# A change to a kernel

A Trainium2 kernel in raw Bass. Each change is traced through the code before it is run; then its result is given, and at the end why.

## The inputs

From the reference program:

~~~python
D_MODEL = 2048
BATCH = 1
SEQ = 256
DEPTH = 1
HEAD_DIM = 128
SB_HEADS = 8
DSA_HEADS = 8
IDX_HEADS = 16
IDX_DIM = 64
TOPK_MAX = 256
D_FF = 5632
CONV_WIDTH = 3
Q_BLOCK = 128
ROPE_THETA = 10000.0
NORM_EPS = 1e-6
N_MOD = 6
SB_WIDTH = SB_HEADS * HEAD_DIM
DSA_WIDTH = DSA_HEADS * HEAD_DIM
IDX_Q_WIDTH = IDX_HEADS * IDX_DIM
IN_SPLIT_SIZES = (SB_WIDTH, SB_WIDTH, SB_WIDTH, DSA_WIDTH, DSA_WIDTH, DSA_WIDTH,
                  IDX_Q_WIDTH, IDX_DIM, IDX_HEADS, D_MODEL, D_MODEL)
IN_WIDTH = 3 * SB_WIDTH + 3 * DSA_WIDTH + IDX_Q_WIDTH + IDX_DIM + IDX_HEADS + 2 * D_MODEL
N_META = 16
CONV_W = D_MODEL // 2
N_CONV_GROUPS = 16
CONV_K = 3
RWKV_W = D_MODEL // 2
HEAD_N = 64
N_RWKV_HEADS = RWKV_W // HEAD_N
DECAY_LORA = 96
AAA_LORA = 96
GATE_LORA = 256
FFN_K = 3
RMS_EPS = 1e-6
GN_EPS = 64e-5
DECAY_SCALE = math.exp(-0.5)
CONV_COLS = 3 * CONV_W
RWKV_COLS = 3 * RWKV_W + DECAY_LORA + AAA_LORA + GATE_LORA
IN_COLS = CONV_COLS + RWKV_COLS
def setup_inputs(seed=0):
    out = dict(first_inputs(seed))
    for name, value in second_inputs(seed + 1).items():
        if name != "x":
            out[name + "_2"] = value
    return out
def setup_inputs(seed=0):
    import zlib
    import numpy as np
    out = dict(_drawn_inputs(seed))
    spreads = {}
    factors = {'conv_b': 4.674,
     'w_decay_up_2': 8.0,
     'a_up_2': 3.4,
     'k_k_2': 8.0,
     'ln_x_w_2': 2.995,
     'ln_x_b_2': 7.735}
    for name, (base, spread) in spreads.items():
        noise = np.random.default_rng([zlib.crc32(name.encode()), seed]).standard_normal(out[name].shape)
        drawn = base * np.exp(spread * noise) if base else spread * noise
        out[name] = jnp.asarray(drawn.astype(out[name].dtype))
    for name, factor in factors.items():
        out[name] = (out[name] * factor).astype(out[name].dtype)
    return out
~~~

## The kernel

This version passes the check below. Parts that the changes do not touch are left out, as marked.

~~~python
import math
from contextlib import ExitStack
import numpy as np
import concourse.bass as bass
from concourse import mybir
F32 = mybir.dt.float32
F32R = mybir.dt.float32r
I32 = mybir.dt.int32
ACT = mybir.ActivationFunctionType
ALU = mybir.AluOpType
AX = mybir.AxisListType.X
P = 128
# ... lines 13 to 15 left out
T = 256
META = 16
# ... lines 18 to 25 left out
KH = KD // 2
# ... lines 27 to 36 left out
MIX_AT = META - HALO
CONV_AT = MIX_AT - HALO
NMIX = NT - MIX_AT
# ... lines 40 to 46 left out
BIG = 1e30
C = 64
NG = 5
MID = C // 2
# ... lines 51 to 73 left out
CONSTS = [("ident", P), ("tri", P), ("heads", P), ("past", 384), ("seen", 384), ("invf", 2), ("sign", 2), ("pick", 30),
          ("causal", P), ("first", C), ("first_turned", C), ("halves", C)] + [(f"level{b}", C) for b in LEVELS]
# ... lines 76 to 84 left out
CROSSED = ("up", "rkv", "up2")
# ... lines 86 to 92 left out
    at, where = 0, {}
# ... lines 94 to 98 left out
    count, before = [0] * NSLOT, {}
    for name, iters, units, slots, dmas in STREAM:
        before[name] = list(count)
# ... lines 102 to 105 left out
    count, before = 0, {}
    for name, iters, units, _, _ in STREAM:
        before[name] = count
# ... lines 109 to 114 left out
class Steps:
# ... lines 116 to 132 left out
    def mark(self, ins):
        self.n += 1
        ins.then_inc(self.sem, 1)
    def wait(self):
        self.eng.wait_ge(self.sem, self.base + self.i * self.per + self.n)
    def __call__(self, ins):
        self.mark(ins)
# ... lines 140 to 152 left out
def build(nc, A, out):
    before, unit0 = landed_before(), units_before()
    with ExitStack() as ctx:
# ... lines 156 to 164 left out
        bank = ctx.enter_context(nc.psum_tensor("bank", [P, 8, 512], F32))
# ... lines 166 to 216 left out
        def const(name):
            lo, hi = cw[name]
            return consts[:, lo:hi]
# ... lines 220 to 283 left out
        nm_ready, w1_done, w1_ready, tt_done, tt_ready, g_done, g_ready, tok_done, tok_ready = (
            sem(n) for n in ("nm_ready", "w1_done", "w1_ready", "tt_done", "tt_ready", "g_done", "g_ready", "tok_done", "tok_ready"))
        xl_done, xl_ready, um_done, um_ready, q_done, q_ready, r2_done, r2_ready, s_half, s_sum, hop_done, h_ready, y_done, y_read = (
            sem(n) for n in ("xl_done", "xl_ready", "um_done", "um_ready", "q_done", "q_ready", "r2_done", "r2_ready", "s_half",
                             "s_sum", "hop_done", "h_ready", "y_done", "y_read"))
# ... lines 289 to 303 left out
        def round_half(phase, u, i, h, n=SLOT):
# ... lines 305 to 308 left out
            nc.scalar.activation(half_of(whi, u, h, n), ring[:, u % PLAN[phase][3], h * n // 2:(h + 1) * n // 2], ACT.Copy)\
# ... lines 310 to 341 left out
        def round_x(phase, u, i, srcs):
# ... lines 343 to 347 left out
            for src in srcs:
                n = src.shape[-1]
                last = nc.scalar.activation(xhi[:, u % 2, at:at + n], src, ACT.Copy)
# ... lines 351 to 395 left out
        past, seen = const("past"), const("seen")
# ... lines 397 to 416 left out
        tiles = work[:, 0:7 * KW * NT].rearrange("p (k t) -> p k t", k=7 * KW)
        R_AT, K_AT, V_AT, A_AT = KW, 2 * KW, 3 * KW, 6 * KW
        B_AT = 5 * KW
        NL0, NL1, KL0, KL1, XA, tB, tK, tV, G0, G1, TT0, TT1 = carve(
            (8, P), (8, P), (8, P), (8, P), (8, P), (512,), (512,), (512,), (8, C), (8, C), (8, C), (8, C), of=mats)
        NLs, KLs, Gs, TTs = (NL0, NL1), (KL0, KL1), (G0, G1), (TT0, TT1)
        W1, NM0, NM1, UM, QT, R2, yM, H1, Ep, rkr, Hg = carve(
            (8, C), (8, C), (8, C), (8, P), (2, 4, C), (2, 4, C), (8, C), (KW, C), (2, T), (2, NT),
            (NG - 2, 2, C), of=spare)
        raM, bM, kM, vM = carve((8, 2, C), (8, C), (8, C), (8, C), of=ring[:, 0:2, :].rearrange("p a n -> p (a n)"))
        NMs = (NM0, NM1)
        NL_meta, TT_meta, G_meta = carve((8, P), (8, C), (8, C), of=ring[:, 2, :])
        NM_meta, = carve((8, C), of=ring[:, 3, :])
        def NL(g):
            return NLs[g % 2] if g else NL_meta
        def TT(g):
            return TTs[g % 2] if g else TT_meta
        def GG(g):
            return Gs[g % 2] if g else G_meta
        def NM(n):
            return NMs[n % 2] if n else NM_meta
        mixT, tok_squares = tiles[:, 2 * KW:4 * KW, :], tiles[:, 4 * KW:6 * KW, :]
        first_inverse = tiles[:, 4 * KW, 0:T]
        spare_const = consts[:, cw["past"][0]:cw["seen"][1]]
        per_token, per_token2 = spare_const[:, 0:NT], spare_const[:, NT:2 * NT]
        zt = bs
        halves_of_p = [slice(0, C), slice(C, P)]
        def combos(g):
            if g == 0:
# ... lines 446 to 451 stand in the diff
            return l if g == 0 else META_LEVELS - 1 + (len(LEVELS) - 1) * (g - 1) + l
        def hop_at(g, n):
            return 1 + (NG - 2) * (g - 1) + n
        def levels(g):
            return META_LEVELS if g == 0 else len(LEVELS)
        def bonus_bank(g, p):
            return 5 + 2 * p if g == 1 else 3 + p
        def pairs_of(at, g):
            return slice(at + 2 * (g - 1), at + 2 * g)
        def by_slot(x, s):
            return x.rearrange("p a (b s t) -> p a b s t", b=2, s=2)[:, :, :, s, :]
        def of_head(m, h):
            return m.rearrange("p (q h) t -> p q h t", h=2)[:, :, h, :]
        def pick_heads(j):
            return const("pick")[:, 14 - 2 * j:14 - 2 * j + RH]
        def all8(x):
            return x.rearrange("p a t -> p (a t)")
# ... lines 469 to 477 left out
        def _(sp):
# ... lines 479 to 573 left out
            free[0] = free[1] = (tok_done, 4)
# ... lines 575 to 598 left out
        def square_tiles(n, ks, src, ready=None):
# ... lines 600 to 626 left out
        def hand_act(n, shift=None, before_last=None):
            m = handed["act"]
            handed["act"] += 1
            for k in range(KD):
# ... lines 631 to 633 left out
                if shift is None:
                    ins = nc.scalar.activation(hhi[:, k, 0:n], hT[:, k, 0:n], ACT.Copy)
                else:
                    ins = nc.scalar.activation(hhi[:, k, 0:n], hT[:, k, 0:n], ACT.Identity, bias=shift[:, k:k + 1])
                ins.then_inc(h_hi, 1)
# ... lines 639 to 649 left out
        def _(pe):
# ... lines 651 to 673 left out
            def halves(quarter, k=KH):
                return range(quarter % 2 * (k // 2), (quarter % 2 + 1) * (k // 2))
            def project(phase, n, i, token_major, dst, between=None):
                for quarter in range(4):
# ... lines 678 to 682 left out
                    for t in range(2):
                        tt = slice(t * P, (t + 1) * P)
                        for k in halves(quarter):
                            kk_ = half * KH + k
                            to, start, stop = bank[:, dst, t * T:(t + 1) * T], kk_ == 0 and t == 0, half == 1 and k == KH - 1
# ... lines 688 to 691 left out
                            last = threefold(to, a, b, start, stop)
# ... lines 693 to 707 left out
            def sb_sums(i):
                for e in range(2):
                    pe.wait_ge(sp_done, i * 2 + (e - 1))
                    sp_ = s_e[:, e, :]
                    nc.tensor.matmul(bank[:, 6 + e, 0:T], const("tri"), sp_[:, 0:T], start=True, stop=False)
                    nc.tensor.matmul(bank[:, 6 + e, P:T], ones[:], sp_[:, T:384], start=False, stop=True)
                    nc.tensor.matmul(bank[:, 6 + e, T:384], const("tri"), sp_[:, T:384], start=True, stop=True)\
# ... lines 715 to 760 left out
            for s in range(4):
                pe.wait_ge(*qi_free[s])
                for quarter in range(4):
# ... lines 764 to 766 left out
                    for t in range(2):
                        for k in halves(quarter):
# ... lines 769 to 775 left out
                if s == 0:
                    sb_values(4)
                    pe.wait_ge(wi_copied, 1)
                    for t in range(2):
                        last = nc.tensor.transpose(bank[:, 4, t * IDX_HEADS:(t + 1) * IDX_HEADS], head_weights[:, t * P:(t + 1) * P],
                                                   const("ident")[0:IDX_HEADS, 0:IDX_HEADS])
# ... lines 782 to 790 left out
            def dsa_turns(i):
                for e in range(2):
                    pe.wait_ge(probs_done, i * 2 + (e - 1))
                    for n in range(3):
                        last = nc.tensor.transpose(bank[:, 6 + e, n * P:(n + 1) * P], s_c[:, e, n * P:(n + 1) * P],
                                                   const("ident"))
# ... lines 797 to 822 left out
            def merge(i):
# ... lines 824 to 827 left out
                for quarter in range(4):
# ... lines 829 to 831 left out
                    for t in range(2):
                        for k in halves(quarter):
# ... lines 834 to 841 left out
                for s, b in enumerate((OUT_A, OUT_B)):
# ... lines 843 to 845 left out
                    for h in range(2):
# ... lines 847 to 850 left out
                        for t in range(2):
                            for k in halves(h):
# ... lines 853 to 857 left out
            def quarter_of_pair(phase, s, u, quarter, i, rhs, width, free, wide=False):
# ... lines 859 to 872 left out
                if by_tile:
                    for k in halves(quarter):
# ... lines 875 to 877 left out
                else:
                    for t in range(2):
                        if quarter == 0 and t:
                            free(2 * s + 1)
                        for k in halves(quarter):
# ... lines 883 to 921 left out
            def turn_res(quarter):
# ... lines 923 to 926 left out
                for b in range(2):
                    for n in range(4):
                        t, f = quarter // 2, 4 * (quarter % 2 * 2 + b) + n
                        last = nc.tensor.transpose(bank[:, 6 + b, n * P:(n + 1) * P], x1[:, f, t * P:(t + 1) * P], const("ident"))
# ... lines 931 to 986 left out
            def beside_conv2(k):
# ... lines 988 to 1005 left out
                if 24 <= k < 24 + KW:
# ... lines 1007 to 1012 left out
                    for e in range(2):
                        last = nc.tensor.matmul(bank[e * RN:(e + 1) * RN, 6 + j % 2, 0:NT],
                                                const("ident")[0:RH, 2 * j + e:2 * j + e + 1].to_broadcast([RH, RN]), per_head,
# ... lines 1016 to 1026 left out
            rows = halves_of_p
            def mm(out_ap, a, b, start=True, stop=True):
                return nc.tensor.matmul(out_ap, a, b, start=start, stop=stop, skip_group_check=True)
            def stationary(src, pad, i, e, a, g):
                return pad[rows[e], i, :] if g == 0 else tiles[rows[e], src + i, a:a + C]
            def both(i, e, a, g):
                if g == 0:
                    return raM[rows[e], i, :, :].rearrange("p a t -> p (a t)")
                return tiles[rows[e], R_AT + i:A_AT + i + 1:A_AT - R_AT, a:a + C]
            def gram_nb(g, b0=3):
                for j, i, c, e, s, a in combos(g):
                    o = bank[rows[s], b0 + j % 2, j // 2 * P:(j // 2 + 1) * P]
                    if g:
                        o = o.rearrange("p (a t) -> p a t", a=2)
                    last = mm(o, stationary(B_AT, bM, i, e, a, g), both(i, e, a, g))
                last.then_inc(nb_done, 1)
            def gram_kb(g, b0=3):
                for j, i, c, e, s, a in combos(g):
                    o = bank[rows[s], b0 + j % 2, j // 2 * P:(j // 2 + 1) * P]
                    if g:
                        o = o.rearrange("p (a t) -> p a t", a=2)
                    last = mm(o, stationary(K_AT, kM, i, e, a, g), both(i, e, a, g))
                last.then_inc(kb_done, 1)
            def gram_nt(g, b0):
# ... lines 1051 to 1082 stand in the diff
            def qt(g):
                pe.wait_ge(um_ready, 2 * g + 2)
                pe.wait_ge(y_read, g)
                for j, i, c, e, s, a in combos(g):
                    last = mm(bank[rows[e], 6 + s, head_cols(j // 2)], UM[rows[s], j, C:P], tB[rows[s], head_cols(j)])
                last.then_inc(q_done, 1)
            def r2(g):
                for j, i, c, e, s, a in combos(g):
                    last = mm(bank[rows[e], 3 + s, head_cols(j // 2)], UM[rows[s], j, C:P], NL(g)[rows[s], j, 0:C])
                last.then_inc(r2_done, 1)
            def outer(g, j, i, c, e, s, start):
                p = i if g == 0 else 2 * c + j // 4
                o = bank[rows[e], 5, head_cols(p)]
                mm(o, tK[rows[s], head_cols(j)], tV[rows[s], head_cols(j)], start=start, stop=False)
                return mm(o, tB[rows[s], head_cols(j)], UM[rows[s], j, 0:C], start=False)
            def own(g, j, e, s, start):
                o = bank[rows[e], 6 + (s if g else 0), head_cols(j // 2 if g else j)]
                mm(o, tV[rows[s], head_cols(j)], KLs[g % 2][rows[s], j, 0:C], start=start, stop=False)
                return mm(o, UM[rows[s], j, 0:C], NL(g)[rows[s], j, 0:C], start=False)
            def sums(g):
                pe.wait_ge(um_ready, 2 * g + 2)
                if g == 0:
                    for j, i, c, e, s, a in combos(g):
                        last = outer(g, j, i, c, e, s, j == 0)
                    last.then_inc(s_sum, 1)
                    for j, i, c, e, s, a in combos(g):
# ... lines 1109 to 1112 left out
                for half in range(2):
                    if half:
                        pe.wait_ge(s_half, g)
                    at = [x for x in combos(g) if x[4] == half and x[2] < NG - 2]
                    rest = [x for x in combos(g) if x[4] != half]
# ... lines 1118 to 1123 left out
            def state(g, c, i, e):
                return H1[rows[e], i, :] if c == 0 else Hg[rows[e], c - 1, i % 2, :]
            def hop(g, n):
# ... lines 1127 to 1132 left out
                for j, i, c, e, s, a in combos(g):
                    if c == n:
                        last = mm(bank[rows[e], 5, head_cols(2 * c + j // 4)], QT[rows[e], s, j // 2, :], state(g, c, i, e), start=False)
                last.then_inc(hop_done, 1)
            def carried(g):
                pe.wait_ge(r2_ready, g)
                pe.wait_ge(h_ready, hop_at(g, NG - 2))
                for j, i, c, e, s, a in combos(g):
                    last = mm(bank[rows[e], 6 + s, head_cols(j // 2)], state(g, c, i, e), R2[rows[e], s, j // 2, :], start=False)
                last.then_inc(y_done, 1)
            def bonus(g):
                if g > 1:
                    pe.wait_ge(tt_set, g + 1)
                    pe.wait_ge(tok_ready, 4 * g)
                for p in range(2):
                    last = nc.tensor.matmul(bank[:, bonus_bank(g, p), 0:NT], const("heads"), rkr[:, p, :], start=True, stop=True)
                last.then_inc(bonus_done, 1)
            def widen(g, l):
                n = level_at(g, l)
                pe.wait_ge(nm_ready, n + 1)
                if l == 0:
                    pe.wait_ge(tt_set, g + 1)
# ... lines 1155 to 1161 stand in the diff
                pe.wait_ge(w1_ready, n + 1)
                if l == 0:
                    pe.wait_ge(g_set, g + 1)
                else:
# ... lines 1166 to 1188 stand in the diff
                        pe.wait_ge((b_copied, c_copied, x_read)[q // 2], i * 2 + (q % 2 - 1))
                    elif q < 4:
                        pe.wait_ge(evac["lora"], q + 1)
                    else:
                        pe.wait_ge(evac["rkv"], 2 * KW + q + 1)
                for s in range(3):
                    pair_of_tiles("conv2", s, i, hx[:, :, :, CONV_AT:NT], NCONV, conv_bank, between=lambda quarter: beside_conv2(12 * i + 4 * s + quarter))
            phase_end(pe, 15, meet=False)
            widen(0, 0)
            pe.wait_ge(kb_ready, 1)
            deepen(0, 0)
            pe.wait_ge(x_read, KW)
            to_tokens(0, 5, B_AT, bM)
            pe.wait_ge(nb_ready, 1)
            to_tokens(0, 6, K_AT, kM)
            widen(0, 1)
            pe.wait_ge(exps_done, 1)
            to_tokens(0, 7, V_AT, vM)
            pe.wait_ge(tok_ready, 1)
            to_tokens(0, 5, A_AT, raM[:, :, 1, :])
# ... lines 1209 to 1215 left out
            pe.wait_ge(tok_ready, 4)
# ... lines 1217 to 1219 left out
            def after(g):
                if g == NG - 1:
                    pe.wait_ge(tok_ready, 4 * g + 4)
# ... lines 1223 to 1225 left out
            for g in range(1, NG):
# ... lines 1227 to 1238 left out
                widen(g, 2)
                sums(h)
                deepen(g, 2)
                if h:
                    pe.wait_ge(r2_ready, h)
                if more:
                    pe.wait_ge(feat_done, n + 1)
                    gram_nb(n)
                if h:
                    hop(h, 0)
                widen(g, 3)
                if more:
                    pe.wait_ge(nb_ready, n + 1)
                    gram_kb(n)
                deepen(g, 3)
                if h:
                    hop(h, 1)
                if more:
                    pe.wait_ge(kb_ready, n + 1)
                    gram_nt(n, 3)
                widen(g, 4)
                tokens_b(g)
                tokens_k(g)
                if h:
                    hop(h, 2)
                deepen(g, 4)
                tokens_v(g)
                tokens_a(g)
                if h:
                    carried(h)
                if more:
                    bonus(n)
            gup = ring[:, 3, 0:2 * W].rearrange("p (k n) -> p k n", k=2)
            def gates(js):
                for j in js:
                    if j >= 3:
                        pe.wait_ge(centred, j - 2)
                    products(bank[:, j % 3, 0:NMIX], [(gup[:, k, j * P:(j + 1) * P], gd[:, k, MIX_AT:NT]) for k in range(2)])\
                        .then_inc(gate_tiles, 1)
            def means(js, at=0):
                for j in js:
                    pe.wait_ge(gate_copied, j + 1)
                    nc.tensor.matmul(bank[:, at + j % 3, 0:NMIX], const("heads"), y_tail[:, j, :], start=True, stop=True)\
                        .then_inc(mean_raw, 1)
            h = NG - 1
            after(h)
            um(h)
            pe.wait_ge(lora_landed, 48)
            gates(range(3))
            qt(h)
            r2(h)
            pe.wait_ge(y_read, NG - 1)
# ... lines 1291 to 1306 left out
            for j in range(KW):
                for e in range(2):
                    last = nc.tensor.matmul(bank[e * RN:(e + 1) * RN, j, 0:NMIX],
                                            const("ident")[0:RH, 2 * j + e:2 * j + e + 1].to_broadcast([RH, RN]), y_heads,
# ... lines 1311 to 1348 left out
        def _(act):
# ... lines 1350 to 1366 left out
            for k in range(KD):
                if k:
                    round_unit("ga", k, 0)
                if k == 2:
                    act.wait_ge(c_ready, 1)
                    for n in range(2):
                        nc.scalar.activation(c_chunk[n], c_all[:, n * LATE:(n + 1) * LATE], ACT.Copy).then_inc(c_ready, 1)
# ... lines 1374 to 1395 left out
            def attended(i, o_sem, yT):
                act.wait_ge(o_sem, i * 2)
                nc.scalar.activation(tile(yT, i * 2 - 2), bank[:, 3, 0:T], ACT.Copy)
                nc.scalar.activation(tile(yT, i * 2 - 1), bank[:, 3, T:2 * T], ACT.Copy).then_inc(o_read, 1)
# ... lines 1400 to 1409 left out
            def sb(i, last):
# ... lines 1411 to 1417 left out
                nc.scalar.activation(qT[:].rearrange("p a t -> p (a t)"), bank[:, 0, :], ACT.Copy).then_inc(q_read, 1)
# ... lines 1419 to 1426 left out
                nc.scalar.activation(kT[:].rearrange("p a t -> p (a t)"), bank[:, 1, :], ACT.Copy).then_inc(k_read, 1)
# ... lines 1428 to 1436 left out
                nc.scalar.activation(vS[:].rearrange("p a t -> p (a t)"), bank[:, 2, :], ACT.Copy).then_inc(v_read, 1)
# ... lines 1438 to 1464 left out
            def dsa_turned(i):
                for e in range(2):
                    act.wait_ge(turned, i * 2 + (e - 1))
                    nc.scalar.activation(s_f[:, e, :], bank[:, 6 + e, 0:384], ACT.Copy).then_inc(turned_read, 1)
# ... lines 1469 to 1472 left out
            def dsa(i, last):
# ... lines 1474 to 1484 left out
                if not first(i):
                    multiplied(act, "dsa", 5, i)
                    act.wait_ge(o2_done, i * 2)
                    nc.scalar.activation(vS[:].rearrange("p a t -> p (a t)"), bank[:, 2, :], ACT.Copy).then_inc(v2_read, 1)
                    attended(i, o2_done, ybT)
                if last:
                    nc.scalar.activation(yas[:, :, 0, :], yaT, ACT.Copy).then_inc(y_hi, 1)
            rotated(act, 4, dsa)
            def merge(i, last):
# ... lines 1494 to 1502 left out
                if first(i):
# ... lines 1504 to 1508 left out
                    nc.scalar.activation(ybs[:, 0:KW // 2, 0, :], ybT[:, 0:KW // 2, :], ACT.Copy).then_inc(y_hi, 1)
                round_unit("merge", 3, i)
                if first(i):
                    attended(4, o2_done, ybT)
                    act.wait_ge(o_read, 8)
                    nc.scalar.activation(ybs[:, KW // 2:KW, 0, :], ybT[:, KW // 2:KW, :], ACT.Copy).then_inc(y_hi, 1)
# ... lines 1515 to 1552 left out
            def linear_act(phase, read, roots=None, then=None):
                _, count, per, _, _ = PLAN[phase]
                def body(i, last):
                    crossed = phase in CROSSED and first(i)
                    if crossed:
# ... lines 1558 to 1564 left out
                    for s in range(2 if crossed else 0, per // 2):
                        if s == 2 and first(i) and phase == "up2":
                            for quarter in range(4):
                                act.wait_ge(res_turned, 2 * quarter + 1)
                                take_turned(quarter, 0, lambda to, src: nc.scalar.activation(to, src, ACT.Copy)).then_inc(turned_back, 1)
# ... lines 1570 to 1582 left out
            def up(s, i):
# ... lines 1584 to 1586 left out
                for t in range(2):
                    q = 2 * s + t
                    nc.scalar.activation(cv[:, q, 0:T], bank[:, q, T:2 * T], ACT.Copy).then_inc(rest_copied, 1)
# ... lines 1590 to 1603 left out
            nc.scalar.activation(hhi[:, :, 0:META], hT[:, :, 0:META], ACT.Copy).then_inc(h_meta, 1)
            by_rows_act("down", lambda u, i: [tile(actT, i * 4 + u)], (acted, KF))
            phase_end(act, 10, meet=False)
            def hand_raw(ready, src, dst, g, then=None):
                for f in range(KD):
                    act.wait_ge(tile_done, ready + f + 1)
                    nc.scalar.activation(dst(hhi, f), src(f), ACT.Copy, scale=g[:, f:f + 1]).then_inc(h_hi, 1)
# ... lines 1611 to 1630 left out
            def rkv(s, i):
                for t in range(2):
# ... lines 1633 to 1636 left out
                    nc.scalar.activation(tile(zr, f), zt[:, t, :], ACT.Copy, scale=m).then_inc(own_done, 1)
# ... lines 1638 to 1642 left out
            def lora(s, i):
                for t, (dst, src, m) in enumerate(lora_parts[2 * s:2 * s + 2]):
                    act.wait_ge(z_ready, 3 * KW + 2 * s + t + 1)
                    nc.scalar.activation(dst, src, ACT.Copy, scale=m).then_inc(own_done, 1)
            linear_act("lora", lora)
            phase_end(act, 14, meet=False)
            def beside_conv2(k):
# ... lines 1650 to 1668 left out
                    nc.scalar.activation(lw[:, :, 0:META], lw[:, :, 0:META], ACT.Exp)
                    nc.scalar.activation(ecm, mids, ACT.Exp)
                if k == 45:
                    act.wait_ge(zeroed, 3)
                    nc.scalar.activation(vM[:, :, 0:META], tiles[:, V_AT:V_AT + KW, 0:META], ACT.Copy).then_inc(exps_done, 1)
            for k in range(48):
                i, s, quarter = k // 12, k // 4 % 3, k % 4
                if k < 44:
                    round_half("conv2", (k // 2 + 2) % 6, (k // 2 + 2) // 6, k % 2)
                beside_conv2(k)
            phase_end(act, 15, meet=False)
            def exps(g):
                if g > 1:
                    act.wait_ge(feat_done, g)
                two = slice(2 * (g - 1), 2 * g)
                nc.scalar.activation(Ep, cums[:, two, META:NT], ACT.Exp)
                nc.scalar.activation(cums[:, two, META:NT], cums[:, two, META:NT], ACT.Exp, scale=-1.0)
                nc.scalar.activation(lw[:, two, META:NT], lw[:, two, META:NT], ACT.Exp).then_inc(exps_done, 1)
# ... lines 1687 to 1704 stand in the diff
                    nc.scalar.activation(UM[:, :, 0:C], bank[:, 4, :].rearrange("p (j t) -> p j t", j=8), ACT.Copy).then_inc(um_ready, 2)
# ... lines 1706 to 1712 stand in the diff
                if g == 0:
                    nc.scalar.activation(yM[:, :, 0:META], bank[:, 6, :].rearrange("p (j t) -> p j t", j=8)[:, :, 0:META], ACT.Copy)\
                        .then_inc(y_read, 1)
                    return
                for s in range(2):
                    ins = nc.scalar.activation(by_slot(tiles[:, pairs_of(R_AT, g), META:NT], s),
                                               bank[:, 6 + s, 0:T].rearrange("p (a b t) -> p a b t", a=2, b=2), ACT.Copy)
                ins.then_inc(y_read, 1)
            all_read(act, "conv2")
            copy_w1(0, 0)
            exps(1)
            copy_tokens(0, 0)
            copy_tokens(0, 1)
            copy_w1(0, 1)
            copy_tokens(0, 2)
            copy_tokens(0, 3)
            copy_w1(0, 2)
            for g in range(1, NG):
# ... lines 1731 to 1743 left out
                if not more:
                    act.wait_ge(bonus_ready, NG - 1)
                    nc.scalar.activation(tiles[:, R_AT:R_AT + KW, 0:META], yM[:, :, 0:META], ACT.Copy)
# ... lines 1747 to 1750 left out
            def copy_gates(js):
                for j in js:
                    act.wait_ge(gate_tiles, j + 1)
                    nc.scalar.activation(y_gate[:, j, :], bank[:, j % 3, 0:NMIX], ACT.Copy).then_inc(gate_copied, 1)
# ... lines 1755 to 1804 left out
            def up2(s, i):
                if s == 0 and not first(i):
                    act.wait_ge(evac["up2"], i * 8)
                if s % 2 == 0:
                    for t in range(2):
                        act.wait_ge(gate_scaled, i * 4 + (s + t + 1))
                        nc.scalar.activation(cv[:, 2 * s + t, 0:T], cv[:, 2 * s + t + 2, HALO:T + HALO], ACT.Copy,
                                             scale=pcol("conv_ffn", 4 * i + (s + t + 2 * KF))).then_inc(tap_done, 1)
                else:
                    multiplied(act, "up2", last_unit("up2", s, i), i)
                    for t in range(2):
                        nc.scalar.activation(us[:, 2 * s + t, :], bank[:, 2 * s + t, T:2 * T], ACT.Copy).then_inc(rest_copied, 1)
# ... lines 1817 to 1824 left out
            for b in range(8):
# ... lines 1826 to 1828 left out
                if b % 4 == 3:
                    act.wait_ge(f_squared, b + 1)
                    step(nc.scalar.activation(f_squares[:, 0, 0:4], f_sums[:, 4 * t:4 * t + 4], ACT.Copy, accum_out=f_means[:, t:t + 1]))
# ... lines 1832 to 1835 left out
        def _(dve):
# ... lines 1837 to 1844 left out
            def turn(n):
# ... lines 1846 to 1851 left out
                step(nc.vector.tensor_scalar(angles[:, 0, :], posf, const("invf")[:, f:f + 1], None, ALU.mult))
# ... lines 1853 to 1899 left out
            def late_sum(before, j, c, cs, at, ring_=late_ring):
                n = j % NSLOT
                dve.wait_ge(late_landed[n], before * (16 // NSLOT) + 16 * (j // NSLOT + 1))
                to = late_sums[:, c, at:at + 1] if isinstance(at, int) else late_sums[:, c, bass.ds(at, 1)]
                nc.vector.scalar_tensor_tensor(ring_[:, n, :], ring_[:, n, :], 1.0, cs, ALU.mult, ALU.mult,
                                               accum_out=to).then_inc(late_used, 1)
# ... lines 1906 to 1971 left out
            step(nc.vector.tensor_scalar(tabs128[:, 0, 0:T], tabs128[:, 0, 0:T], const("sign")[:, 0:1], None, ALU.mult))
            step.mark(nc.vector.tensor_scalar(tabs64[:, 0, :], tabs64[:, 0, :], const("sign")[:, 1:2], None, ALU.mult))
# ... lines 1974 to 2187 left out
            def linear_dve(phase, read, inverses=None, then=None, beside=None):
                _, count, per, _, _ = PLAN[phase]
                def body(i, last):
                    step.begin(i)
                    crossed = phase in CROSSED and first(i)
                    if crossed:
# ... lines 2194 to 2202 left out
                    for s in range(2 if crossed else 0, per // 2):
# ... lines 2204 to 2352 left out
            def beside_conv2(k):
# ... lines 2354 to 2375 left out
                elif k == 20:
                    step.wait()
                    step.mark(nc.vector.tensor_copy(mids[:, :, 0], cums[:, :, META_MID]))
                    step(nc.vector.tensor_copy(mids[:, :, 1:NG], cums[:, :, META + MID:NT:C]))
# ... lines 2380 to 2382 left out
                elif 21 <= k < 23:
                    for i in range(4 * (k - 21), 4 * (k - 21) + 4):
                        c = cums[:, i, META:NT].rearrange("p (c t) -> p c t", c=NG - 1)
                        step.mark(nc.vector.tensor_tensor(c, c, mids[:, i, 1:NG].unsqueeze(2).to_broadcast([P, NG - 1, C]), ALU.subtract))
# ... lines 2387 to 2405 left out
            def over(x, n):
                return x.unsqueeze(1).to_broadcast([P, n, x.shape[-1]])
# ... lines 2408 to 2429 left out
            def features_meta():
                m = slice(0, META)
                dve.wait_ge(zeroed, 3)
                nc.vector.scalar_tensor_tensor(raM[:, :, 1, m], lw[:, :, m], -1.0, kk[:, :, m], ALU.mult, ALU.mult)
                nc.vector.tensor_tensor(bM[:, :, m], aa[:, :, m], cums[:, :, m], ALU.mult)
                nc.vector.tensor_tensor(raM[:, :, 0, m], Ep0, zr[:, 0:KW, m], ALU.mult)
                nc.vector.tensor_tensor(decay[:, :, 0], Ep0[:, :, META - 1], ecm[:, :, 1], ALU.mult)
                nc.vector.tensor_tensor(kM[:, :, m], zr[:, KW:2 * KW, m], cums[:, :, m], ALU.mult).then_inc(feat_done, 1)
# ... lines 2438 to 2457 left out
            def features(g):
                for p in range(2):
                    i = 2 * (g - 1) + p
                    ins = nc.vector.scalar_tensor_tensor(rkr[:, p, :], zr[:, i, :], param("r_k", i), zr[:, KW + i, :], ALU.mult, ALU.mult)
                step(ins)
                dve.wait_ge(exps_done, g + 1)
                m, two = slice(META, NT), slice(2 * (g - 1), 2 * g)
                nc.vector.scalar_tensor_tensor(kk[:, two, m], lw[:, two, m], -1.0, kk[:, two, m], ALU.mult, ALU.mult)
                nc.vector.tensor_tensor(zr[:, two, m], Ep, zr[:, two, m], ALU.mult)
            def features_rest(g):
                m, two = slice(META, NT), slice(2 * (g - 1), 2 * g)
                nc.vector.tensor_tensor(decay[:, two, 1:NG - 1], Ep[:, :, C - 1:T - 1:C], ecm[:, two, 2:NG], ALU.mult)
                nc.vector.tensor_tensor(tiles[:, pairs_of(K_AT, g), m], tiles[:, pairs_of(K_AT, g), m], cums[:, two, m], ALU.mult)
                nc.vector.tensor_tensor(aa[:, two, m], aa[:, two, m], cums[:, two, m], ALU.mult).then_inc(feat_done, 1)
            def masked(dst, b0, name, width):
                for h in range(2):
                    b = bank[:, b0 + h, 0:4 * width].rearrange("p (q t) -> p q t", q=4)
                    ins = nc.vector.scalar_tensor_tensor(of_head(dst, h), b, BIG, over(const(name), 4), ALU.min, ALU.mult)
                return ins
            def take_nb(g, b0=3):
                dve.wait_ge(nb_done, g + 1)
                masked(NL(g), b0, "causal", P).then_inc(nb_ready, 1)
            def take_kb(g, b0=3):
                dve.wait_ge(kb_done, g + 1)
# ... lines 2482 to 2497 stand in the diff
                t = GG(g).rearrange("p a t -> p (a t)")
                nc.vector.tensor_tensor(t, t, bank[:, 2, :], ALU.add).then_inc(g_ready, 1)
            def take_qt(g):
                dve.wait_ge(q_done, g)
                for s in range(2):
                    ins = nc.vector.tensor_tensor(QT[:, s, :, :], bank[:, 6 + s, 0:T].rearrange("p (q t) -> p q t", q=4),
                                                  over(const("halves"), 4), ALU.add)
                ins.then_inc(q_ready, 1)
            def take_r2(g):
                dve.wait_ge(r2_done, g)
                for s in range(2):
                    ins = nc.vector.tensor_tensor(R2[:, s, :, :].rearrange("p (a b) t -> p a b t", a=2),
                                                  bank[:, 3 + s, 0:T].rearrange("p (a b t) -> p a b t", a=2, b=2),
                                                  by_slot(tiles[:, pairs_of(R_AT, g), META:NT], s), ALU.add)
                ins.then_inc(r2_ready, 1)
            def take_first():
                dve.wait_ge(s_sum, 1)
                nc.vector.tensor_tensor(H1, bank[:, 5, :].rearrange("p (i v) -> p i v", i=KW),
                                        decay[:, :, 0:1].to_broadcast([P, KW, C]), ALU.mult).then_inc(h_ready, 1)
            def take_hop(g, n):
                dve.wait_ge(hop_done, (NG - 2) * (g - 1) + n + 1)
                nc.vector.tensor_tensor(Hg[:, n, :, :], bank[:, 5, n * P:(n + 1) * P].rearrange("p (a v) -> p a v", a=2),
                                        decay[:, 2 * (g - 1):2 * g, n + 1:n + 2].to_broadcast([P, 2, C]), ALU.mult).then_inc(h_ready, 1)
            def take_bonus(g):
                dve.wait_ge(bonus_done, g)
                for p in range(2):
                    i = 2 * (g - 1) + p
                    ins = nc.vector.tensor_tensor(lw[:, i, :], zr[:, 2 * KW + i, :], bank[:, bonus_bank(g, p), 0:NT], ALU.mult)
                ins.then_inc(bonus_ready, 1)
            dve.wait_ge(lo_done, twice("conv2", 5, 3) + 2)
            take_nb(0, 6)
            take_nt(0, 0)
            begin_g(0)
            phase_end(dve, 15, meet=False)
            all_read(dve, "conv2")
            take_kb(0, 2)
            conv_hidden(3)
            features(1)
            add_turned(0, 0)
            add_g(0, 0)
            features_rest(1)
            conv_taps(3)
            add_turned(0, 1)
            add_g(0, 1)
# ... lines 2542 to 2549 stand in the diff
                more = n < NG
                add_turned(g, 0)
                add_g(g, 0)
                if more:
                    features(n)
                if h:
                    take_qt(h)
                add_turned(g, 1)
                add_g(g, 1)
                if h:
                    take_r2(h)
                if more:
                    features_rest(n)
                add_turned(g, 2)
                add_g(g, 2)
                if h == 0:
                    take_first()
# ... lines 2567 to 2576 left out
                if more:
                    take_nt(n, 3)
# ... lines 2579 to 2589 left out
            def gate_y(js):
                for n in range(js.start, js.stop + 1):
                    if n < js.stop:
                        dve.wait_ge(kk_scaled, KW + n + 1)
                        step.wait()
                        ins = nc.vector.scalar_tensor_tensor(y_tail[:, n, :], y_tail[:, n, :], param("ln_b", n), lw[:, n, MIX_AT:NT],
# ... lines 2596 to 2601 left out
                    if n < js.stop:
                        step.mark(ins)
# ... lines 2604 to 2655 left out
            def add_mixed(at):
                if at < KD:
                    ins = nc.vector.scalar_tensor_tensor(mixT[:, at, MIX_AT:NT], mixT[:, at, MIX_AT:NT], param("g_post_mix", at), rms[:, 0:NMIX],
# ... lines 2659 to 2663 left out
                if at < KD:
                    step.mark(ins)
# ... lines 2666 to 2738 left out
        def _(pool):
# ... lines 2740 to 2762 left out
            nc.gpsimd.memset(reset[:, META:NT:C], 0.0).then_inc(zeroed, 1)
            pool.wait_ge(lo_done, twice("conv2", 3, 3) + 2)
            nc.gpsimd.memset(raM, 0.0)
            nc.gpsimd.memset(bM, 0.0)
            nc.gpsimd.memset(kM, 0.0).then_inc(zeroed, 1)
            pool.wait_ge(lo_done, twice("conv2", 4, 3) + 2)
            nc.gpsimd.memset(vM, 0.0).then_inc(zeroed, 1)
            for g in range(NG):
                for l in range(levels(g)):
# ... lines 2772 to 2779 left out
                    nc.gpsimd.tensor_tensor(NM(n), NL(g)[:, :, C:P],
                                            const(f"level{LEVELS[l]}").unsqueeze(1).to_broadcast([P, 8, C]), ALU.mult).then_inc(nm_ready, 1)
def constant_block():
# ... lines 2783 to 2789 left out
    put("ident", (p == j).astype(np.float32))
# ... lines 2791 to 2799 left out
        at = np.arange(P) % d
# ... lines 2801 to 2805 left out
    s, t = p % C, np.arange(C)[None, :]
# ... lines 2807 to 2810 left out
    put("first_turned", level(1, t, s))
    put("halves", (s == t).astype(np.float32))
# ... lines 2813 to 2857 left out
~~~

## The check

Each version is built for the chip and then run in the instruction-level simulator with its race detector on. The run must end, and the outputs must be finite and agree with the reference within bounds. A version can fail by a data race, a semaphore race, a deadlock, NaN or inf, wrong values, a read of memory that it has not written, or a refusal by the build. The simulator fills memory that was never written with NaN and refuses most reads of bytes that still belong to an earlier tile. The race detector takes semaphore waits and drains, with what follows from them, as order. Queue order serves between TensorE's matmuls and transposes, except in the row-tile case below; on another engine it does not order a compute instruction's write after an earlier compute instruction's read, whatever the distance. It also counts as data races, when nothing orders them, two engines on one PSUM bank and 32-partition quadrant, reads included; two matmuls from different row tiles of one tiling mode into one bank and quadrant; and two Pool instructions in which different Q7 cores both read or both write the same 16 partitions, the cores being counted from each operand's start partition. A wait on an engine's compute instruction covers its earlier compute instructions. Most reads of SBUF or PSUM bytes last written under another tensor's name are refused, padding included.

## Change 1, to the kernel above

~~~diff
--- before.py
+++ after.py
@@ -446,6 +446,12 @@
                 return [(i, i, None, e, e, 0) for i in range(KW) for e in range(2)]
             return [(4 * p + 2 * b + e, 2 * (g - 1) + p, 2 * b + s, e, s, META + P * b + C * s)
                     for p in range(2) for b in range(2) for s in range(2) for e in range(2)]
+        def crossed(g, e, s):
+            return s if g == 0 else s ^ e
+        def in_banks(b0, at):
+            return bank[:, b0:b0 + 2, at * C:(at + 4) * C].rearrange("p h (q t) -> p h q t", q=4)
+        def by_head(m):
+            return m.rearrange("p (q h) t -> p h q t", h=2)
         def level_at(g, l):
             return l if g == 0 else META_LEVELS + len(LEVELS) * (g - 1) + l
         def turn_at(g, l):
@@ -1051,32 +1057,35 @@
                 for j, i, c, e, s, a in combos(g):
                     last = mm(bank[rows[s], b0 + j % 2, j // 2 * C:(j // 2 + 1) * C], stationary(A_AT, raM[:, :, 1, :], i, e, a, g),
                               stationary(B_AT, bM, i, e, a, g))
+                    if g and e:
+                        last = mm(bank[rows[crossed(g, e, s)], b0 + 1, (4 + j // 2) * C:(5 + j // 2) * C], stationary(B_AT, bM, i, e, a, g),
+                                  stationary(A_AT, raM[:, :, 1, :], i, e, a, g))
                 last.then_inc(nt_done, 1)
-            def to_tokens(g, b, src, pad):
+            def shared(r, b0, at, g, j, e):
                 if g == 0:
-                    for j, i, c, e, s, a in combos(g):
-                        last = mm(bank[rows[e], b, i * C:(i + 1) * C], pad[rows[e], i, :], const("halves")[rows[e], :])
-                else:
-                    for q in range(4):
-                        a = META + q % 2 * P
-                        last = nc.tensor.transpose(bank[:, b, q * P:(q + 1) * P], tiles[:, src + 2 * (g - 1) + q // 2, a:a + P],
-                                                   const("ident"))
+                    return bank[rows[r], b0, head_cols(j)]
+                return bank[rows[r], b0 + e, (at + j // 2) * C:(at + j // 2 + 1) * C]
+            def to_tokens(g, b, src, pad, at=0, across=False):
+                for j, i, c, e, s, a in combos(g):
+                    last = mm(shared(crossed(g, e, s) if across else s, b, at, g, j, e), stationary(src, pad, i, e, a, g),
+                              const("halves")[rows[e], :])
                 last.then_inc(tok_done, 1)
             def head_cols(j):
                 return slice(j * C, (j + 1) * C)
             def xl(g):
                 for j, i, c, e, s, a in combos(g):
-                    last = mm(bank[rows[s], 3, head_cols(j)], KLs[g % 2][rows[s], j, C:P], tV[rows[s], head_cols(j)])
+                    last = mm(shared(crossed(g, e, s), 3, 0, g, j, e), KLs[g % 2][rows[s], j, C:P], tV[rows[s], head_cols(j)])
                 last.then_inc(xl_done, 1)
             def um(g):
                 pe.wait_ge(xl_ready, g + 1)
                 pe.wait_ge(g_ready, level_at(g, levels(g) - 1) + 1)
                 for j, i, c, e, s, a in combos(g):
-                    G = GG(g)[rows[s], j, :]
+                    at = rows[crossed(g, e, s)]
+                    G = GG(g)[at, j, :]
                     if g == 0:
-                        last = mm(bank[rows[s], 4, head_cols(j)], G, XA[rows[s], j, 0:C])
+                        last = mm(bank[rows[s], 4, head_cols(j)], G, XA[at, j, 0:C])
                     else:
-                        last = mm(bank[rows[s], 4 + j // 4, j % 4 * P:(j % 4 + 1) * P], G, XA[rows[s], j, :])
+                        last = mm(bank[rows[s], 4 + e, j // 2 * P:(j // 2 + 1) * P], G, XA[at, j, :])
                     if g and j == 3 and e == 1 and s == 1:
                         last.then_inc(um_done, 1)
                 last.then_inc(um_done, 2 if g == 0 else 1)
@@ -1155,7 +1164,7 @@
                 else:
                     pe.wait_ge(tt_ready, turn_at(g, l - 1) + 1)
                 for j, i, c, e, s, a in combos(g):
-                    last = mm(bank[rows[s], 0, head_cols(j)], NM(n)[rows[s], j, :], TT(g)[rows[s], j, :])
+                    last = mm(shared(crossed(g, e, s), 0, 0, g, j, e), NM(n)[rows[s], j, :], TT(g)[rows[s], j, :])
                 last.then_inc(w1_done, 1)
             def deepen(g, l):
                 n = level_at(g, l)
@@ -1166,23 +1175,25 @@
                     pe.wait_ge(g_ready, n)
                 if l < levels(g) - 1:
                     for j, i, c, e, s, a in combos(g):
-                        last = mm(bank[rows[s], 1, head_cols(j)], GG(g)[rows[s], j, :], W1[rows[s], j, :])
+                        at = rows[crossed(g, e, s)]
+                        last = mm(shared(s, 1 if g == 0 else 0, 4, g, j, e), GG(g)[at, j, :], W1[at, j, :])
                     last.then_inc(tt_done, 1)
                 for j, i, c, e, s, a in combos(g):
-                    last = mm(bank[rows[s], 2, head_cols(j)], W1[rows[s], j, :], GG(g)[rows[s], j, :])
+                    at = rows[crossed(g, e, s)]
+                    last = mm(bank[at, 2, head_cols(j)], W1[at, j, :], GG(g)[at, j, :])
                 last.then_inc(g_done, 1)
             def tokens_b(g):
                 if g < NG - 1:
                     pe.wait_ge(tt_set, g + 2)
                 to_tokens(g, 3, B_AT, bM)
             def tokens_k(g):
-                to_tokens(g, 4, K_AT, kM)
+                to_tokens(g, 3, K_AT, kM, at=4)
             def tokens_v(g):
                 pe.wait_ge(tok_ready, 4 * g + 1)
                 to_tokens(g, 3, V_AT, vM)
             def tokens_a(g):
                 pe.wait_ge(tok_ready, 4 * g + 2)
-                to_tokens(g, 4, A_AT, raM[:, :, 1, :])
+                to_tokens(g, 3, A_AT, raM[:, :, 1, :], at=4, across=True)
             for i in range(4):
                 def conv_bank(q):
                     if i:
@@ -1687,18 +1698,24 @@
             def copy_w1(g, l):
                 n = level_at(g, l)
                 act.wait_ge(w1_done, n + 1)
-                nc.scalar.activation(W1.rearrange("p a t -> p (a t)"), bank[:, 0, :], ACT.Copy).then_inc(w1_ready, 1)
+                if g == 0:
+                    nc.scalar.activation(W1.rearrange("p a t -> p (a t)"), bank[:, 0, :], ACT.Copy).then_inc(w1_ready, 1)
+                else:
+                    nc.scalar.activation(by_head(W1), in_banks(0, 0), ACT.Copy).then_inc(w1_ready, 1)
             def copy_tokens(g, k):
                 act.wait_ge(tok_done, 4 * g + k + 1)
-                b = (5, 6, 7, 5)[k] if g == 0 else 3 + k % 2
-                if k == 3:
-                    ins = nc.scalar.activation(XA[:, :, C:P], bank[:, b, :].rearrange("p (j t) -> p j t", j=8), ACT.Copy)
+                to = XA[:, :, C:P] if k == 3 else (tB, tK, tV)[k].rearrange("p (j t) -> p j t", j=8)
+                if g == 0:
+                    ins = nc.scalar.activation(to, bank[:, (5, 6, 7, 5)[k], :].rearrange("p (j t) -> p j t", j=8), ACT.Copy)
                 else:
-                    ins = nc.scalar.activation((tB, tK, tV)[k], bank[:, b, :], ACT.Copy)
+                    ins = nc.scalar.activation(by_head(to), in_banks(3, k % 2 * 4), ACT.Copy)
                 ins.then_inc(tok_ready, 1)
             def copy_xl(g):
                 act.wait_ge(xl_done, g + 1)
-                nc.scalar.activation(XA[:, :, 0:C], bank[:, 3, :].rearrange("p (j t) -> p j t", j=8), ACT.Copy).then_inc(xl_ready, 1)
+                if g == 0:
+                    nc.scalar.activation(XA[:, :, 0:C], bank[:, 3, :].rearrange("p (j t) -> p j t", j=8), ACT.Copy).then_inc(xl_ready, 1)
+                else:
+                    nc.scalar.activation(by_head(XA[:, :, 0:C]), in_banks(3, 0), ACT.Copy).then_inc(xl_ready, 1)
             def copy_um(g):
                 if g == 0:
                     act.wait_ge(um_done, 2)
@@ -1706,7 +1723,8 @@
                     return
                 for half in range(2):
                     act.wait_ge(um_done, 2 * g + half + 1)
-                    nc.scalar.activation(UM[:, 4 * half:4 * half + 4, :], bank[:, 4 + half, :].rearrange("p (j t) -> p j t", j=4),
+                    nc.scalar.activation(by_head(UM[:, 4 * half:4 * half + 4, :]),
+                                         bank[:, 4:6, half * T:(half + 1) * T].rearrange("p h (q t) -> p h q t", q=2),
                                          ACT.Copy).then_inc(um_ready, 1)
             def copy_y(g):
                 act.wait_ge(y_done, g + 1)
@@ -2482,16 +2500,26 @@
                 masked(KLs[g % 2], b0, "causal", P).then_inc(kb_ready, 1)
             def take_nt(g, b0):
                 dve.wait_ge(nt_done, g + 1)
-                step(masked(TT(g), b0, "first_turned", C))
+                ins = masked(TT(g), b0, "first_turned", C)
+                if g:
+                    ins = nc.vector.scalar_tensor_tensor(of_head(GG(g), 1), bank[:, b0 + 1, 4 * C:8 * C].rearrange("p (q t) -> p q t", q=4), BIG,
+                                                         over(const("first"), 4), ALU.min, ALU.mult)
+                step(ins)
                 nc.vector.tensor_tensor(TT(g), TT(g), over(const("halves"), 8), ALU.add).then_inc(tt_set, 1)
             def begin_g(g):
                 dve.wait_ge(nb_ready, g + 1)
-                step(nc.vector.tensor_tensor(GG(g), NL(g)[:, :, C:P], over(const("first"), 8), ALU.mult))
+                if g:
+                    step(nc.vector.tensor_tensor(of_head(GG(g), 0), of_head(NL(g), 0)[:, :, C:P], over(const("first"), 4), ALU.mult))
+                else:
+                    step(nc.vector.tensor_tensor(GG(g), NL(g)[:, :, C:P], over(const("first"), 8), ALU.mult))
                 nc.vector.tensor_tensor(GG(g), GG(g), over(const("halves"), 8), ALU.add).then_inc(g_set, 1)
             def add_turned(g, l):
                 dve.wait_ge(tt_done, turn_at(g, l) + 1)
-                t = TT(g).rearrange("p a t -> p (a t)")
-                nc.vector.tensor_tensor(t, t, bank[:, 1, :], ALU.add).then_inc(tt_ready, 1)
+                if g == 0:
+                    t, u = TT(g).rearrange("p a t -> p (a t)"), bank[:, 1, :]
+                else:
+                    t, u = by_head(TT(g)), in_banks(0, 4)
+                nc.vector.tensor_tensor(t, t, u, ALU.add).then_inc(tt_ready, 1)
             def add_g(g, l):
                 n = level_at(g, l)
                 dve.wait_ge(g_done, n + 1)
@@ -2542,8 +2570,8 @@
             take_nb(1)
             take_kb(1)
             add_g(0, 2)
+            take_nt(1, 3)
             begin_g(1)
-            take_nt(1, 3)
             take_bonus(1)
             for g in range(1, NG):
                 h, n = g - 1, g + 1
~~~

### Trace

1. The diff, in order.
- New helpers: `crossed` (g>0: s^e), `in_banks` (two banks, four 64-column blocks each), `by_head` (j = 2q+h).
- `gram_nt`: adds a turned product for e=1, g>0, in bank b0+1, columns 4C:8C.
- `to_tokens`: the g>0 transposes become matmuls into banks b..b+1 at column block `at`.
- `xl`, `um`, `widen`, `deepen`: head 1 takes swapped row halves. xl goes to banks 3/4, um to 4+e, and W1 and the turned product to banks 0/1 at blocks 0 and 4.
- `tokens_k` and `tokens_a` go from bank 4 to base 3 with at=4.
- ACT: `copy_w1`, `copy_tokens`, `copy_xl` and `copy_um` read two banks.
- DVE: `take_nt` fills the odd heads of GG, `begin_g` the even ones, and `add_turned` reads banks 0/1. `take_nt(1,3)` moves before `begin_g(1)`.

2. Head indexing. For g>0, j = 4p+2b+e, so j%2=e and j//2=2p+b, from 0 to 3. Does `by_head` match `shared`? With e=1, p=1, b=0: j=5, bank b0+1, block 2. `by_head` gives h=1, q=2, which is j=5. It matches. `copy_um`, half 1: j=4..7 lie at j//2=2,3, columns 256:512 of banks 4 and 5, which is `half * T:(half + 1) * T`. The increment `j == 3 and e == 1 and s == 1` still follows every j<4 product.

3. Row tiles. Do two row tiles meet in one bank and quadrant?
- to_tokens, g>0: contraction rows[e], bank 3+e, so each bank has one row tile.
- xl and widen: contraction rows[s], output rows[s^e], bank +e. Bank e=0 gets 0→0 and 1→1; bank e=1 gets 0→1 and 1→0. Each quadrant has one row tile.
- um and the turned part of deepen: contraction rows[s^e], output rows[s], bank +e. Again one each.
- The G product uses `at` for both contraction and output in bank 2, also one each.
- gram_nt's extra product is on row tile e=1 in bank b0+1, as is the first one.
- g=0: r=s=e, so a quadrant sees one tile.
This question closes.

4. Operand halves. W1 is written at rows[s^e] and read at `at`. The XA left part comes from xl at crossed rows, and the right part from tokens_a with `across=True`, also crossed. um reads both at `at`. UM lands at rows[s], where qt, r2 and outer read it. TT stays at rows[s], and NM at rows[s] in widen. GG for odd heads must be swapped: the new product has stationary B and moving A on rows[crossed], the same product as columns C:P of nb, and it is masked with "first". The mathematics holds.

5. GG initialisation. `begin_g` adds halves over all of GG(g), so its odd heads must be filled first. `take_nt(1,3)` now precedes `begin_g(1)`, and `step(ins)` stands after the odd-head write. At n>1 the position of begin_g(n) is left out. At n>2 the buffer GG(n) was last read by um(n-2). Whether that read precedes gram_nt(n) depends partly on omitted PE lines 1227 to 1238. No finding rests on it.

6. Banks 0/1. `deepen` waits `w1_ready, n + 1` before writing blocks 4..7 of banks 0/1, so ACT has finished reading blocks 0..3. The next widen waits `tt_ready`, so DVE has finished reading blocks 4..7. G keeps bank 2. For these banks, sharing between W1 and the turned product is ordered by those two waits.

7. Banks 3/4 in the token section. First trip, g=1: `gram_nt(2, 3)`, `widen(1, 4)`, `tokens_b(1)`, `tokens_k(1)`.
- tokens_b waits `tt_set` ≥3, so DVE has read the nt product, including the odd-head part. It writes banks 3 and 4, blocks 0..3, both partition halves, and raises tok_done to 5.
- tokens_k has no wait: `to_tokens(g, 3, K_AT, kM, at=4)` writes banks 3 and 4, blocks 4..7, and raises tok_done to 6.
- ACT's `copy_tokens(1, 0)` waits `tok_done` ≥ 4·1+0+1 = 5 and reads `in_banks(3, 0)`: banks 3 and 4, all partitions.

Is ACT's read ordered against the writes of tokens_k? The wait at 5 is met by tokens_b alone, and tokens_k waits for no `tok_ready`. Before the change the read was of bank 3 and the writes were in bank 4. Now both touch banks 3 and 4 in all quadrants. Disjoint columns do not help: the Trainium skill's PSUM page makes a collision a matter of bank × quadrant, reads included, and says to guard by that and not by address.

8. Could an omitted ACT wait order it? ACT lines 1731 to 1743 are left out, so the place of the calls in the g loop is not visible. A second pair tests this. After hop and `deepen(1, 4)`, tokens_v waits `tok_ready` ≥ 5, which is the copy of b only. It then writes banks 3/4 blocks 0..3, while `copy_tokens(1, 1)` reads banks 3/4 blocks 4..7. `deepen(1, 4)` waits w1_ready, which would cover that copy only if ACT issued it before `copy_w1(1, 4)`.

9. A third pair has no deepen in between: `tokens_v(g)` then `tokens_a(g)`. tokens_a waits `tok_ready` ≥ 4g+2 = 6, the copy of k. `copy_tokens(1, 2)` waits tok_done ≥ 7, met by tokens_v, and reads banks 3/4 blocks 0..3. tokens_a writes banks 3/4 blocks 4..7. Its `tok_ready` count of 6 excludes copy 2, which is what brings it to 7. The only printed wait between them leaves the read and the write concurrent. An omitted ACT wait would have to reach past tokens_a to separate them, and nothing printed suggests one. Before the change these were bank 3 against bank 4.

10. Other places. `bonus(n)` waits `tok_ready` ≥ 4n = 4g+4, so all four copies are finished before banks 3/4 are reused. xl now also writes bank 4, where bonus p=1 stood. Its wait for the bonus reads is in lines left out, so it is undecided. g=0 keeps banks 5, 6, 7, 5 with its printed waits. The new operands have at most four dimensions, PSUM is read by ACT and DVE only, and each DVE instruction has one PSUM tensor. No refusal by the build appears.

11. Weighing. Layout, masks and row tiles agree, so values would come out right if banks did not collide. The first fault met is at g=1: PE's tokens_k writes banks 3 and 4 while ACT's copy of tokens_b reads them. The pairs k/v and v/a follow, with waits one copy short for the shared banks. No deadlock is seen, and the counts are unchanged. The forecast is a data race by PSUM bank conflict, uncertain only in so far as the ACT loop is not printed.

Verdict before the run: it fails with a data race (chance of passing: 6 in 100).

### Result

The version failed with a data race.

~~~text
PsumBankConflict: PSUM bank conflict (core 0): Activation READ(bank) and the earlier PE WRITE(bank) both use PSUM bank 3, partitions 0-31, and nothing orders them: the earlier instruction is PE instruction #14229 and engine Activation is only synchronized with PE instructions through #14216.
Prior Instruction I-8941 :  PE Matmult out=[dt.float32@bank_set+1984:[[4096, 64], [1, 64]]] in=[dt.float32@consts_61_set+1442:[[1826, 64], [1, 64]], dt.float32@work_79_set+4768:[[18432, 64], [1, 64]]] start_tensor_calc=True stop_tensor_calc=True tile_size=(64, 64) tile_position=(0, 0) 
Current Instruction I-14891 : ACT Activation wait:S[tok_done]>=5 out=[dt.float32@mats_58_set+5120:[[8704, 128], [64, 2], [128, 4], [1, 64]]] in=[dt.float32@bank_set+1536:[[4096, 128], [512, 2], [1, 256]], 0, 1, 0] func=ActivationFunctionType.Copy  update:S[tok_ready]++1
~~~

## Trying a fix

Step 7: ACT, after tok_done >= 5, reads bank 3 while tokens_k's Matmult, +1984, writes it. tokens_k, tokens_v and tokens_a need tok_ready 4g+1, 4g+2 and 4g+3. The same slip is in copy_um: half 0 reads banks 4 and 5 during j >= 4; it needs um_done 2g+2.

~~~diff
--- before.py
+++ after.py
@@ -1188,10 +1188,11 @@
                 to_tokens(g, 3, B_AT, bM)
             def tokens_k(g):
+                pe.wait_ge(tok_ready, 4 * g + 1)
                 to_tokens(g, 3, K_AT, kM, at=4)
             def tokens_v(g):
-                pe.wait_ge(tok_ready, 4 * g + 1)
+                pe.wait_ge(tok_ready, 4 * g + 2)
                 to_tokens(g, 3, V_AT, vM)
             def tokens_a(g):
-                pe.wait_ge(tok_ready, 4 * g + 2)
+                pe.wait_ge(tok_ready, 4 * g + 3)
                 to_tokens(g, 3, A_AT, raM[:, :, 1, :], at=4, across=True)
             for i in range(4):
@@ -1723,5 +1724,5 @@
                     return
                 for half in range(2):
-                    act.wait_ge(um_done, 2 * g + half + 1)
+                    act.wait_ge(um_done, 2 * g + 2)
                     nc.scalar.activation(by_head(UM[:, 4 * half:4 * half + 4, :]),
                                          bank[:, 4:6, half * T:(half + 1) * T].rearrange("p h (q t) -> p h q t", q=2),
~~~

Each token product now follows every earlier token copy, and both copy_um reads follow all um products, whose total for g is 2g+2. The new risk is deadlock if the left-out ACT loop puts a copy behind later PE work. It likely does not, since the old waits already held it before carried. An unprinted begin_g order or bank 4 wait could still fail. Chance of passing: 80 in 100.

The patched version passed the check.

The run confirms that the four waits together clear the reported race and deadlock nowhere; the patched version was not run on a chip. The patch cures the fault. The `copy_um` line was not tested alone. Given up are the overlap of token copies with the next product and of half 0's copy with the later um products. The forecast's "the old waits already held it" guesses at the left-out ACT loop and holds for two copies: `tokens_a` waited `4 * g + 2`, now `4 * g + 3`. The new wait in `tokens_k` also asks for copy 0 before `deepen(g, 4)`, where no old wait asked for it. That this does not deadlock rests on the run, since the ACT loop is left out.

## Why change 1 failed

The deciding rule is one bank × quadrant, whatever the columns, reads included. It stands in the check's text and in the Trainium skill's PSUM page. Before the change, for g > 0, each token copy read one of banks 3 and 4 while the next product wrote the other, and um's two halves lay apart in banks 4 and 5, so an early increment was enough.

A chip would be harmed when the two overlap: that page measures wrong reads and PSUM_COLLISION even at disjoint columns.

The trace in hindsight. The forecast was right, by the real cause. Step 7 decided it, and the message names exactly its pair. The doubt of step 8, whether an omitted ACT wait ordered it, is settled for copy 0 only; no run reported the k/v and v/a pairs, and the patched version orders both by waits on tok_ready.

One false step: step 8 says "After hop and `deepen(1, 4)`", but at g=1 h is 0 (likely, as `h, n = g - 1, g + 1` on DVE), so `if h:` skips the hop.

Step 2 checked um's indices but missed a like hazard: `copy_um` half 0 read banks 4 and 5 while um wrote j=4..7 there. No run reported it, and the patched version makes both halves wait for um_done 2g+2. Steps 5, 8 and 10 met left-out lines.

To carry over. When a change spreads results over two shared PSUM banks, recheck every early increment and split copy by bank and quadrant: a wait that covers only the first part no longer protects the read from the next part's writes.
